# Rework of the seven-product pair multiplication: PSUM-held partial sums, in-place weight combinations, and pairs overlapped through a `then` pipeline

A Trainium2 kernel in Tile, reviewed for correctness before it was run.

## The reference

~~~python
import jax, jax.numpy as jnp
from jax import lax
import numpy as np
D_MODEL = 1024
BATCH = 1
SEQ = 1024
DEPTH = 1
D_CONV = D_MODEL
CONV_A_WIDTH = 3
EXPAND = 2
D_INNER = EXPAND * D_MODEL
HEAD_DIM = 64
N_HEADS = D_INNER // HEAD_DIM
N_GROUPS = 4
D_STATE = 128
SSD_CONV_WIDTH = 4
CHUNK = 128
D_XBC = D_INNER + 2 * N_GROUPS * D_STATE
D_FF = 2816
FFN_CONV_WIDTH = 3
N_IN = 2 * D_MODEL + 3 * D_CONV + D_INNER + D_XBC + N_HEADS
EPS = 1e-5
DT_MIN = 1e-3
DT_MAX = 1e-1
kernel_name = "hybrid_shortconv_ssd_gated_merge_convffn"
def rmsnorm(x, w):
    xf = x.astype(jnp.float32)
    y = xf * lax.rsqrt(jnp.mean(xf * xf, axis=-1, keepdims=True) + EPS)
    return (y * w.astype(jnp.float32)).astype(x.dtype)
def causal_dwconv(x, w):
    k, c = w.shape
    return lax.conv_general_dilated(
        x, w[:, None, :].astype(x.dtype), window_strides=(1,), padding=[(k - 1, 0)],
        dimension_numbers=("NWC", "WIO", "NWC"), feature_group_count=c)
def ssd_chunked_scan(xh, dt, a, bmat, cmat):
    b, s, h, p = xh.shape
    g, n = bmat.shape[-2:]
    j = h // g
    c = s // CHUNK
    x_ = (xh.astype(jnp.float32) * dt[..., None]).reshape(b, c, CHUNK, g, j, p)
    log_a = jnp.moveaxis((dt * a).reshape(b, c, CHUNK, g, j), 2, -1)
    bc = bmat.astype(jnp.float32).reshape(b, c, CHUNK, g, n)
    cc = cmat.astype(jnp.float32).reshape(b, c, CHUNK, g, n)
    a_cum = jnp.cumsum(log_a, axis=-1)
    causal = jnp.tril(jnp.ones((CHUNK, CHUNK), dtype=bool))
    seg = a_cum[..., :, None] - a_cum[..., None, :]
    decay_in = jnp.exp(jnp.where(causal, seg, -jnp.inf))
    cb = jnp.einsum("bclgn,bcsgn->bcgls", cc, bc)
    y_diag = jnp.einsum("bcgjls,bcsgjp->bclgjp", cb[:, :, :, None] * decay_in, x_)
    decay_to_end = jnp.exp(a_cum[..., -1:] - a_cum)
    states = jnp.einsum("bclgn,bcgjl,bclgjp->bcgjpn", bc, decay_to_end, x_)
    chunk_decay = jnp.exp(a_cum[..., -1])
    def step(carry, inp):
        st, dec = inp
        return carry * dec[..., None, None] + st, carry
    init = jnp.zeros((b, g, j, p, n), jnp.float32)
    _, prev = lax.scan(step, init, (jnp.moveaxis(states, 1, 0), jnp.moveaxis(chunk_decay, 1, 0)))
    prev = jnp.moveaxis(prev, 0, 1)
    y_off = jnp.einsum("bclgn,bcgjpn,bcgjl->bclgjp", cc, prev, jnp.exp(a_cum))
    return (y_diag + y_off).reshape(b, s, h, p)
def gated_group_rmsnorm(y, z, w):
    bsz, s, d = y.shape
    yf = (y.astype(jnp.float32) * jax.nn.silu(z.astype(jnp.float32))).reshape(bsz, s, N_GROUPS, d // N_GROUPS)
    yf = yf * lax.rsqrt(jnp.mean(yf * yf, axis=-1, keepdims=True) + EPS)
    return (yf.reshape(bsz, s, d) * w.astype(jnp.float32)).astype(y.dtype)
def hybrid_mixer(u, w_in, conv_a_w, w_a_out, ssd_conv_w, ssd_conv_b, dt_bias, a_log,
                 d_skip, ssd_norm_w, w_s_out, w_o):
    bsz, s, _ = u.shape
    proj = u @ w_in
    sizes = [D_MODEL, D_MODEL, D_CONV, D_CONV, D_CONV, D_INNER, D_XBC, N_HEADS]
    offsets = np.cumsum(sizes)[:-1].tolist()
    gate_a, gate_s, b_a, c_a, v_a, z, xbc, dt_raw = jnp.split(proj, offsets, axis=-1)
    y_a = (b_a * causal_dwconv(c_a * v_a, conv_a_w)) @ w_a_out
    xbc = jax.nn.silu(causal_dwconv(xbc, ssd_conv_w) + ssd_conv_b)
    xs, bs, cs = jnp.split(xbc, [D_INNER, D_INNER + N_GROUPS * D_STATE], axis=-1)
    xh = xs.reshape(bsz, s, N_HEADS, HEAD_DIM)
    dt = jax.nn.softplus(dt_raw.astype(jnp.float32) + dt_bias.astype(jnp.float32))
    a = -jnp.exp(a_log.astype(jnp.float32))
    y = ssd_chunked_scan(xh, dt, a,
                         bs.reshape(bsz, s, N_GROUPS, D_STATE),
                         cs.reshape(bsz, s, N_GROUPS, D_STATE))
    y = y + d_skip.astype(jnp.float32)[:, None] * xh.astype(jnp.float32)
    y = y.reshape(bsz, s, D_INNER).astype(u.dtype)
    y_s = gated_group_rmsnorm(y, z, ssd_norm_w) @ w_s_out
    merged = jax.nn.sigmoid(gate_a) * y_a + jax.nn.sigmoid(gate_s) * y_s
    return merged @ w_o
def conv_gated_mlp(v, w_up, ffn_conv_w, ffn_conv_b, w_down):
    hv = v @ w_up
    h1, h3 = jnp.split(hv, 2, axis=-1)
    h1 = causal_dwconv(h1, ffn_conv_w) + ffn_conv_b
    return (jax.nn.silu(h1) * h3) @ w_down
def setup_inputs(seed: int = 0) -> dict:
    key = jax.random.key(seed)
    ks = jax.random.split(key, 24)
    f32 = jnp.float32
    def nrm(k, shape, scale):
        return jax.random.normal(k, shape, f32) * scale
    dt0 = jnp.exp(jax.random.uniform(ks[9], (DEPTH, N_HEADS), f32)
                  * (np.log(DT_MAX) - np.log(DT_MIN)) + np.log(DT_MIN))
    dt_bias = dt0 + jnp.log(-jnp.expm1(-dt0))
    return {
        "x": nrm(ks[0], (BATCH, SEQ, D_MODEL), 1.0),
        "norm_mix_w": 1.0 + nrm(ks[1], (DEPTH, D_MODEL), 0.02),
        "w_in": nrm(ks[2], (DEPTH, D_MODEL, N_IN), D_MODEL ** -0.5),
        "conv_a_w": nrm(ks[3], (DEPTH, CONV_A_WIDTH, D_CONV), CONV_A_WIDTH ** -0.5),
        "w_a_out": nrm(ks[4], (DEPTH, D_CONV, D_MODEL), D_CONV ** -0.5),
        "ssd_conv_w": nrm(ks[5], (DEPTH, SSD_CONV_WIDTH, D_XBC), SSD_CONV_WIDTH ** -0.5),
        "ssd_conv_b": nrm(ks[6], (DEPTH, D_XBC), 0.02),
        "dt_bias": dt_bias,
        "a_log": jnp.log(jax.random.uniform(ks[7], (DEPTH, N_HEADS), f32, 1.0, 16.0)),
        "d_skip": 1.0 + nrm(ks[8], (DEPTH, N_HEADS), 0.02),
        "ssd_norm_w": 1.0 + nrm(ks[10], (DEPTH, D_INNER), 0.02),
        "w_s_out": nrm(ks[11], (DEPTH, D_INNER, D_MODEL), D_INNER ** -0.5),
        "w_o": nrm(ks[12], (DEPTH, D_MODEL, D_MODEL), D_MODEL ** -0.5),
        "norm_ffn_w": 1.0 + nrm(ks[13], (DEPTH, D_MODEL), 0.02),
        "w_up": nrm(ks[14], (DEPTH, D_MODEL, 2 * D_FF), D_MODEL ** -0.5),
        "ffn_conv_w": nrm(ks[15], (DEPTH, FFN_CONV_WIDTH, D_FF), FFN_CONV_WIDTH ** -0.5),
        "ffn_conv_b": nrm(ks[16], (DEPTH, D_FF), 0.02),
        "w_down": nrm(ks[17], (DEPTH, D_FF, D_MODEL), D_FF ** -0.5),
        "final_norm_w": 1.0 + nrm(ks[18], (D_MODEL,), 0.02),
    }
def reference(x, norm_mix_w, w_in, conv_a_w, w_a_out, ssd_conv_w, ssd_conv_b, dt_bias,
              a_log, d_skip, ssd_norm_w, w_s_out, w_o, norm_ffn_w, w_up, ffn_conv_w,
              ffn_conv_b, w_down, final_norm_w):
    h = x
    for l in range(DEPTH):
        u = rmsnorm(h, norm_mix_w[l])
        h = h + hybrid_mixer(u, w_in[l], conv_a_w[l], w_a_out[l], ssd_conv_w[l], ssd_conv_b[l],
                             dt_bias[l], a_log[l], d_skip[l], ssd_norm_w[l], w_s_out[l], w_o[l])
        v = rmsnorm(h, norm_ffn_w[l])
        h = h + conv_gated_mlp(v, w_up[l], ffn_conv_w[l], ffn_conv_b[l], w_down[l])
    return rmsnorm(h, final_norm_w)
_drawn_inputs = setup_inputs
def setup_inputs(seed=0):
    import zlib
    import numpy as np
    out = dict(_drawn_inputs(seed))
    spreads = {}
    factors = {'ssd_conv_b': 4.161,
     'd_skip': 8.0,
     'ssd_norm_w': 5.981,
     'norm_ffn_w': 4.302,
     'ffn_conv_b': 6.617,
     'final_norm_w': 2.902}
    for name, (base, spread) in spreads.items():
        noise = np.random.default_rng([zlib.crc32(name.encode()), seed]).standard_normal(out[name].shape)
        drawn = base * np.exp(spread * noise) if base else spread * noise
        out[name] = __import__('jax').numpy.asarray(drawn.astype(out[name].dtype))
    for name, factor in factors.items():
        out[name] = (out[name] * factor).astype(out[name].dtype)
    return out
~~~

## The kernel before

This version passed the check below.

Parts that the change does not touch are left out, as marked.

~~~python
from contextlib import ExitStack
import concourse.bass as bass
import concourse.tile as tile
from concourse import mybir
from concourse._compat import with_exitstack
from concourse.masks import make_identity
F32 = mybir.dt.float32
F32R = mybir.dt.float32r
AF = mybir.ActivationFunctionType
ALU = mybir.AluOpType
PSUM = bass.MemoryType.PSUM
DRAM = bass.MemoryType.DRAM
P = 128
SEQ = 1024
DM = 1024
HALF = 512
NK = DM // P
NG = 4
NH = 32
HG = NH // NG
HD = 64
DFF = 2816
NFF = DFF // P
KF = NFF // 2
NCH = SEQ // P
EPS = 1e-5
GA, GS, BA, CA, VA, ZZ, XB, BB, CB = 0, 8, 16, 24, 32, 40, 56, 72, 76
NIN = 80 * P
NRAW, NW, NBIG, NB4, NC2, NT2, NROW = 3, 13, 14, 3, 6, 3, 6
LO_DVE = ("t1", "b22")
NWAT = 1
BEFORE = (
    ("xb", 16), ("z", 0), ("xb", 18), ("z", 2), ("xb", 20), ("xb", 22), ("xb", 0), ("xb", 2),
)
BESIDE = (
    ("xb", 4), ("z", 4), ("xb", 6), ("z", 6), ("ca", 0), ("ca", 1), ("ba", 0),
    ("xb", 8), ("z", 8), ("xb", 10), ("z", 10), ("ca", 2), ("ca", 3), ("ba", 2),
    ("xb", 12), ("z", 12), ("xb", 14), ("z", 14), ("ca", 4), ("ca", 5), ("ba", 4),
    ("ca", 6), ("ca", 7), ("ba", 6), ("gs", 0), ("gs", 2), ("gs", 4), ("gs", 6), ("ga", 6),
)
D0, DSTEP = 11, 6
STAGES = LOAD_M, LOAD_IN, DECAY, TRANS, LOAD_Z, DIAG, SQUARES, NORM = -9, -9, -6, -4, -3, 0, 3, 6
AHEAD = 300
# ... lines 44 to 47 left out
def tile_block(
# ... lines 49 to 51 left out
    norm_mix_w: bass.AP,
    w_in: bass.AP,
    w_dt: bass.AP,
    conv_a_w: bass.AP,
# ... lines 56 to 64 left out
    norm_ffn_w: bass.AP,
    w_up: bass.AP,
    ffn_conv_w: bass.AP,
    ffn_conv_b: bass.AP,
# ... lines 69 to 71 left out
):
    nc = tc.nc
    pe, dve, act, pool, sp = nc.tensor, nc.vector, nc.scalar, nc.gpsimd, nc.sync
    def mkpool(name, bufs, **kw):
        return ctx.enter_context(tc.tile_pool(name=name, bufs=bufs, **kw))
# ... lines 77 to 83 left out
    scm = mixer.enter_context(tc.tile_pool(name="scm", bufs=1))
    cur = {"b4": scm, "n": NB4}
    def big_tile(name, dt=F32, shape=(P, 4, HALF)):
        return big.tile(list(shape), dt, tag="big", name=name, bufs=NBIG)
    def s4(name):
        return scr.tile([P, SEQ + 4], F32, tag="s4", name=name, bufs=3)
    def b4(name, shape=(P, SEQ)):
        return cur["b4"].tile(list(shape), F32, tag="b4", name=name, bufs=cur["n"])
    def extra_tile(name, dt=F32, shape=(P, 4, HALF)):
        return cur["x"].tile(list(shape), dt, tag="x", name=name, bufs=4)
    def c2(name, dt=F32):
        return scr.tile([P, HALF], dt, tag="c2", name=name, bufs=NC2)
    def t2(name):
        return scr.tile([P, HALF], F32, tag="t2", name=name, bufs=NT2)
    def w2(name, dt=F32R):
        return wp.tile([P, HALF], dt, tag="w", name=name, bufs=NW)
    def row(name, w=2 * P):
        return cur["row"].tile([P, w], F32, tag="row", name=name, bufs=NROW)
    def tiny(name, w=1):
        return scr.tile([P, w], F32, tag="tiny", name=name, bufs=12)
    def mm_tile(name):
        return psm.tile([P, HALF], F32, tag="mm", name=name)
    def sd_tile(name):
        return psm.tile([P, HALF], F32, tag="sd", name=name)
    def const(shape, name, src=None):
        t = cst.tile(shape, F32, name=name)
        if src is not None:
            sp.dma_start(t, src)
        return t
    def split(v, hi, lo, eng=None):
        act.copy(hi, v)
        (eng or pool).tensor_tensor(lo, v, f32(hi), op=ALU.subtract)
    def wsplit(v, name, eng=None):
        hi, lo = w2(f"h_{name}"), w2(f"l_{name}")
        split(v, hi, lo, eng)
        return hi, lo
    def load(src, name, pool=None):
        raw = (pool or wp).tile([P, 1024], F32, tag="raw", name=f"raw_{name}", bufs=2 if pool else NRAW)
# ... lines 122 to 130 left out
    pows = []
    def rms_rows(src, wb, name, dst, junk=None):
        ss = tiny(f"ss_{name}")
        act.activation(dst if junk is None else junk, src, AF.Square, accum_out=ss)
# ... lines 135 to 138 left out
        dve.scalar_tensor_tensor(dst, src, r, wb, op0=ALU.mult, op1=ALU.mult)
    def transposed(v, name, f=sd_tile):
        pts = []
        for q in range(2):
            pt = (sd_tile, f)[q](f"pt{q}_{name}")
            for k in range(4):
                kk = 4 * q + k
# ... lines 146 to 148 left out
    COMBOS = ("a11", "a12", "a22", "s1", "s2", "s3", "s4")
    def operand(name, first=True):
        names = COMBOS[:2] if first else COMBOS[2:]
        return {
            c: (big_tile(f"{name}{c}h", F32R), big_tile(f"{name}{c}l", F32R)) for c in names
# ... lines 154 to 158 left out
    def fill_second(A, vts, name, own=None):
        pts, sls, sm = [], [], []
        for v, t in vts:
            pts.append(transposed(v, f"{name}{t}", mm_tile))
            sls.append(slice(t * P, (t + 1) * P))
        def piece(nm, i, f):
            return f(f"{nm}_{name}{vts[i][1]}").rearrange("p (k t) -> p k t", k=4)
        def spare(i, n):
            t = vts[i][0][:, halves[n]] if own is None else own.tile(
                [P, HALF], F32, tag="own", name=f"own{n}_{name}{vts[i][1]}", bufs=4
            )
            return t.rearrange("p (k t) -> p k t", k=4)
        def put(c, i, val, eng=dve):
            split(val, A[c][0][:, :, sls[i]], A[c][1][:, :, sls[i]], eng)
        def whole(c, i, o):
            hi, lo = (f32(t[:, :, sls[i]]) for t in A[c])
            pool.tensor_tensor(o, hi, lo, op=ALU.add)
            return o
        both = range(len(vts))
        a11 = [whole("a11", i, piece("a11", i, c2)) for i in both]
        s1 = [piece("s1", i, c2) for i in both]
        for i in both:
            act.copy(s1[i], pts[i][1])
            dve.tensor_tensor(s1[i], s1[i], pts[i][0], op=ALU.add)
            put("s1", i, s1[i])
        s3 = [spare(i, 0) for i in both]
        for i in both:
            dve.tensor_tensor(s1[i], s1[i], a11[i], op=ALU.subtract)
            put("s2", i, s1[i])
            dve.tensor_tensor(s3[i], a11[i], pts[i][0], op=ALU.subtract)
        a12 = [whole("a12", i, spare(i, 1)) for i in both]
        for i in both:
            put("s3", i, s3[i], pool)
            put("a22", i, pts[i][1])
        for i in both:
            dve.tensor_tensor(a12[i], a12[i], s1[i], op=ALU.subtract)
            put("s4", i, a12[i])
    def product(ps, c, w, start=True, stop=True):
        hi, lo = (t.rearrange("p (k c) -> p k c", k=4) for t in w)
        n = 0
        for wt, ct in ((hi, c[0]), (hi, c[1]), (lo, c[0])):
            for k in range(4):
                pe.matmul(
                    ps, wt[:, k, :], ct[:, k, :],
                    start=(start and n == 0), stop=(stop and n == 11),
                )
                n += 1
    class Pair:
        def __init__(self, A, src1, src2, name, pool=None):
            self.A, self.src2, self.name = A, src2, name
            self.r1 = load(src1, f"1{name}", pool)
        def prod(self, c, v, nm, f=mm_tile):
            name = self.name
            ps = f(f"p{nm}{name}")
            eng = dve if nm in LO_DVE else pool
            product(ps, self.A[c], wsplit(v, f"{nm}{name}", eng))
            tick()
            return ps
        def first(self, d1, late=False):
            self.d1 = d1
            p = self.prod("a11", self.r1[:, :HALF], "b11")
            self.m1 = c2(f"m1{self.name}")
            act.copy(self.m1, p)
            p = self.prod("a12", self.r1[:, HALF:], "b21")
            dve.tensor_tensor(d1[:, :HALF], self.m1, p, op=ALU.add)
            if not late:
                self.operands()
        def operands(self):
            name, b11 = self.name, self.r1[:, :HALF]
            self.r2 = load(self.src2, f"2{name}")
            self.t1, self.t2, self.t3 = (t2(f"t{i}{name}") for i in (1, 2, 3))
            pool.tensor_tensor(self.t1, self.r2[:, :HALF], b11, op=ALU.subtract)
            pool.tensor_tensor(self.t2, self.r2[:, HALF:], self.t1, op=ALU.subtract)
            pool.tensor_tensor(
                self.t3, self.r2[:, HALF:], self.r2[:, :HALF], op=ALU.subtract
            )
        def second(self, d2):
            name, m1, d1 = self.name, self.m1, self.d1
            b21, t1, tb = self.r1[:, HALF:], self.t1, self.t2
            b22 = self.r2[:, HALF:]
            p5 = self.prod("s1", t1, "t1", sd_tile)
            p = self.prod("s2", tb, "t2")
            u2 = c2(f"u2{name}")
            dve.tensor_tensor(u2, m1, p, op=ALU.add)
            p = self.prod("s3", self.t3, "t3")
            u3 = c2(f"u3{name}")
            dve.tensor_tensor(u3, u2, p, op=ALU.add)
            dve.tensor_tensor(u2, u2, p5, op=ALU.add)
            dve.tensor_tensor(d2[:, HALF:], u3, p5, op=ALU.add)
            pool.tensor_tensor(tb, tb, b21, op=ALU.subtract)
            p = self.prod("a22", tb, "t4", sd_tile)
            dve.tensor_tensor(d1[:, HALF:], u3, p, op=ALU.subtract)
            p = self.prod("s4", b22, "b22", sd_tile)
            dve.tensor_tensor(d2[:, :HALF], u2, p, op=ALU.add)
    def pair(A, src1, src2, name, d1, d2):
        p = Pair(A, src1, src2, name)
        p.first(d1)
        p.second(d2)
    slots, clock = {}, [None]
    def tick():
        if clock[0] is not None:
            clock[0] += 1
            for f in slots.pop(clock[0], ()):
                f()
    xd_ = [dram.tile([P, 10, SEQ], F32, name=f"ssd_in{g}") for g in range(NG)]
    tad = dram.tile([P, NK, SEQ], F32, name="tad")
    gad = dram.tile([P, NK, SEQ], F32, name="gad")
    gsd = dram.tile([P, NK, SEQ], F32, name="gsd")
    mad = dram.tile([P, NK, SEQ], F32, name="mad")
    acd = dram.tile([2, P, P], F32, name="acd")
    yd, rd = {}, {}
    for g in range(NG):
        for hf in range(2):
            yd[g, hf] = dram.tile([P, 4, HALF], F32, name=f"yd{g}{hf}")
            rd[g, hf] = dram.tile([HALF], F32, name=f"rd{g}{hf}")
    ead = dram.tile([2, P, P], F32, name="ead")
    ced = dram.tile([P, 2], F32, name="ced")
    hd = dram.tile([NCH, P, DM], F32, name="hd")
    gd = dram.tile([NFF, P, SEQ], F32, name="gd")
    s3d = dram.tile([KF, P, HALF], F32, name="s3d")
    s21d = dram.tile([KF, P, SEQ], F32, name="s21d")
    s4d = dram.tile([KF, P, HALF], F32, name="s4d")
    td = dram.tile([KF, 4, P, HALF], F32, name="td")
    QT = 2 * P
    zeros = const([P, 4], "zeros")
    dve.memset(zeros, 0.0)
    nw = s4("nw_mix")[:, :DM]
    xs = []
    for t in range(0, NCH, 2):
# ... lines 288 to 293 left out
    U = operand("u")
    def u_norm(t):
        rms_rows(xs[t], nw, f"x{t}", xs[t], s4(f"sq{t}")[:, :DM])
    for t in range(4):
        u_norm(t)
        fill_first(U, xs[t], t, f"u{t}")
    rows_ = ExitStack()
    tk = scm.tile([P, 3, 2, 4, NH], F32, name="tk")
    cdb = scm.tile([P, 4, NH, 2], F32, name="cdb")
    tri = scm.tile([P, P], F32, name="tri")
# ... lines 304 to 308 left out
    cur["row"] = rows_.enter_context(tc.tile_pool(name="rowp", bufs=1))
    dt_ps = sd_tile("ps_dt")[:, :QT]
    dt_n = 0
    def dt_weights(v, nm):
        res = []
        for k in range(0, 4, 2):
            hi, lo = (
                w2(f"wdt{nm}{k}{s}")[:, : 2 * 224].rearrange("p (k c) -> p k c", k=2)
                for s in "hl"
            )
# ... lines 319 to 325 left out
    def dt_add(w, c, qs):
        nonlocal dt_n
        for q in qs:
            ts = slice((q % 2) * QT, (q % 2 + 1) * QT)
            for wi, ci in ((0, 0), (0, 1), (1, 0)):
                for k in range(4):
                    pe.matmul(
                        dt_ps, w[k // 2][wi][:, k % 2, 96 - 32 * q : 224 - 32 * q],
                        U[c][ci][:, k, ts], start=(dt_n == 0), stop=(dt_n == 95),
                    )
                    dt_n += 1
    wdt = row("wdt").rearrange("p (k c) -> p k c", k=NK)
    sp.dma_start(wdt, w_dt)
    dt1 = dt_weights(wdt[:, :4, :], "1")
    dt_add(dt1, "a11", (0, 1))
    dt2 = dt_weights(wdt[:, 4:, :], "2")
    dt_add(dt2, "a12", (0, 1))
    wdf = row("wdf").rearrange("p (k c) -> p k c", k=NK)[:, :4, :]
    pool.tensor_tensor(wdf, wdt[:, 4:, :], wdt[:, :4, :], op=ALU.subtract)
    head = []
    U.update(operand("u", False))
    for j in range(0, 4, 2):
        for t in (4 + j, 5 + j):
            u_norm(t)
        fill_second(U, [(xs[t], t - 4) for t in (4 + j, 5 + j)], "u", cur["row"])
        p = Pair(U, w_in[GA + j], w_in[GA + j + 1], f"g{GA + j}", cur["row"])
        p.first(b4(f"gt{j}"), True)
        head.append(p)
    p = Pair(U, w_in[GA + 4], w_in[GA + 5], f"g{GA + 4}")
    p.first(s4("gt4")[:, :SEQ], True)
    head.append(p)
    head[0].operands()
    dt_add(dt1, "s1", (2, 3))
    dt3 = dt_weights(wdf, "3")
    dt_add(dt3, "a22", (2, 3))
    scw = const([P, 24, 4], "scw", ssd_conv_w)
    scb = const([P, 24], "scb", ssd_conv_b)
    dtb = const([P, 1], "dtb", dt_bias)
    nega = const([P, 1], "nega", a_log)
    act.activation(nega, nega, AF.Exp)
    dve.tensor_scalar(nega, nega, -1.0, None, op0=ALU.mult)
    caw = const([P, NK, 3], "caw", conv_a_w)
    fcw = const([P, NFF, 3], "fcw", ffn_conv_w)
    fcb = const([P, NFF], "fcb", ffn_conv_b)
    dsk = const([P, NH // 2], "dsk", d_skip)
    wns = const([P, NH // 2], "wns", ssd_norm_w)
    ones = const([P, P], "ones")
    dve.memset(ones, 1.0)
    def decays(ps):
        zt = row("zt")
        dve.tensor_scalar(zt, ps, dtb, None, op0=ALU.add)
        ee = row("ee")
        act.activation(ee, zt, AF.Abs)
        act.activation(ee, ee, AF.Exp, scale=-1.0)
        s1 = row("s1")
        dve.tensor_scalar(s1, ee, 2.0, None, op0=ALU.add)
        dve.reciprocal(s1, s1)
        dve.tensor_tensor(s1, ee, s1, op=ALU.mult)
        s2 = ee
        dve.tensor_tensor(s2, s1, s1, op=ALU.mult)
        pp = row("pp")
        dve.tensor_scalar(pp, s2, 1.0 / 15, None, op0=ALU.mult)
        for k in (13, 11, 9, 7, 5, 3):
            dve.scalar_tensor_tensor(pp, pp, 1.0 / k, s2, op0=ALU.add, op1=ALU.mult)
        dve.scalar_tensor_tensor(pp, pp, 1.0, s1, op0=ALU.add, op1=ALU.mult)
        dve.tensor_scalar(zt, zt, 0.0, None, op0=ALU.max)
        dtv = s1
        dve.scalar_tensor_tensor(dtv, pp, 2.0, zt, op0=ALU.mult, op1=ALU.add)
        la = zt
        dve.tensor_scalar(la, dtv, nega, None, op0=ALU.mult)
        ac = s2
        for c in range(2):
            cs = slice(c * P, (c + 1) * P)
# ... lines 399 to 401 left out
        na = pp
        dve.tensor_scalar(na, ac, -1.0, None, op0=ALU.mult)
        for c in range(2):
            sp.dma_start(acd[c], na[:, c * P : (c + 1) * P])
        ac3 = ac.rearrange("h (c l) -> h c l", c=2)
        ea = row("ea")
        act.activation(ea, ac, AF.Exp)
        for c in range(2):
            sp.dma_start(ead[c], ea[:, c * P : (c + 1) * P])
        dd = la
        dve.tensor_tensor(
            dd.rearrange("h (c l) -> h c l", c=2),
            ac3[:, :, P - 1 : P].to_broadcast([P, 2, P]), ac3, op=ALU.subtract,
        )
        act.activation(dd, dd, AF.Exp)
# ... lines 417 to 424 left out
        tkf = tk.rearrange("p a c q h -> p (a c q h)")
        for b, arrs in enumerate(((ac, dtv), (dd,))):
            w = len(arrs) * QT
            pt = sd_tile(f"tkp{b}")[:, :w]
            for a, arr in enumerate(arrs):
                for c in range(2):
                    o = (2 * a + c) * P
                    pe.transpose(pt[:, o : o + P], arr[:, c * P : (c + 1) * P], ident)
            act.copy(tkf[:, b * HALF : b * HALF + w], pt)
    def ssd_slot(t):
        return (t // 4, t % 4) if t < 16 else ((t - 16) % 4, 4 + (t - 16) // 4)
    def taps(cv, ci, w, b):
        n = w.shape[1]
        act.activation(
            cv, ci[:, n - 1 : n - 1 + SEQ], AF.Identity, scale=w[:, n - 1 : n], bias=b
        )
        for j in range(n - 1):
            dve.scalar_tensor_tensor(
                cv, ci[:, j : j + SEQ], w[:, j : j + 1], cv, op0=ALU.mult, op1=ALU.add
            )
    def conv4(ci, t):
        cv = b4(f"cv{t}")
        taps(cv, ci, scw[:, t, :], scb[:, t : t + 1])
        act.activation(cv, cv, AF.Silu)
        g, slot = ssd_slot(t)
        act.dma_start(xd_[g][:, slot, :], cv)
    def xbc_pair(t):
        cis = [s4(f"xbc{t + i}") for i in range(2)]
        for ci in cis:
            pool.memset(ci[:, 0:3], 0.0)
        d = [ci[:, 3 : 3 + SEQ] for ci in cis]
        pair(U, w_in[XB + t], w_in[XB + t + 1], f"xb{t}", *d)
        for i in range(2):
            conv4(cis[i], t + i)
    def z_pair(t):
        zs = [b4(f"z{t + i}") for i in range(2)]
        pair(U, w_in[ZZ + t], w_in[ZZ + t + 1], f"z{t}", *zs)
        for i, z in enumerate(zs):
            act.activation(z, z, AF.Silu)
            act.dma_start(xd_[(t + i) // 4][:, 6 + (t + i) % 4, :], z)
    taken = {}
    def ca_pair(i):
        cc = b4(f"cc{i}")
        pr = s4(f"pr{i}")
        pool.memset(pr[:, 0:2], 0.0)
        pv = pr[:, 2 : 2 + SEQ]
        pair(U, w_in[CA + i], w_in[VA + i], f"cv{i}", cc, pv)
        dve.tensor_tensor(pv, pv, cc, op=ALU.mult)
        dve.tensor_scalar(cc, pv, caw[:, i, 2:3], None, op0=ALU.mult)
        for j in range(2):
            dve.scalar_tensor_tensor(
                cc, pr[:, j : j + SEQ], caw[:, i, j : j + 1], cc, op0=ALU.mult, op1=ALU.add
            )
        taken[i] = cc
    def ba_pair(i0):
        bs = [s4(f"ba{i0 + i}")[:, :SEQ] for i in range(2)]
        pair(U, w_in[BA + i0], w_in[BA + i0 + 1], f"ba{i0}", *bs)
        for i in range(2):
            cc = taken.pop(i0 + i)
            dve.tensor_tensor(cc, cc, bs[i], op=ALU.mult)
            sp.dma_start(tad[:, i0 + i, :], cc)
    def gate_pair(b, dst, j):
        gt = [b4(f"gt{b + j + i}") for i in range(2)]
        pair(U, w_in[b + j], w_in[b + j + 1], f"g{b + j}", *gt)
        gates_done(gt, dst, j)
    def gates_done(gts, dst, j):
        for i, gt in enumerate(gts):
            act.activation(gt, gt, AF.Tanh, scale=0.5)
            act.dma_start(dst[:, j + i, :], gt)
    for i, p in enumerate(head):
        if i:
            p.operands()
        d2 = b4(f"gt{2 * i + 1}")
        p.second(d2)
        gates_done((p.d1, d2), gad, 2 * i)
    decays(dt_ps)
    rows_.close()
    ssp = mixer.enter_context(tc.tile_pool(name="ssp", bufs=1))
    def heads(t):
        return t.rearrange("p (h d) -> p h d", h=HG)
    def tiles(t):
        return t.rearrange("p (j l) -> p j l", j=4)
    states, decayed, stats = {}, {}, {}
    def ssd_chunk(s):
        g, c = divmod(s, NCH)
        nm = f"{g}_{c}"
        q, cc = c // 2, c % 2
        hsl = slice(g * HG, (g + 1) * HG)
        ts = slice(c * P, (c + 1) * P)
        hts = slice((c % 4) * P, (c % 4 + 1) * P)
        hq = slice(q * NH + g * HG, q * NH + (g + 1) * HG)
        m = ssp.tile([P, HG, P], F32, tag="m", name=f"m{nm}", bufs=2)
        act.dma_start(m, acd[cc, hq].unsqueeze(0).to_broadcast([P, HG, P]))
        yield
        inp = ssp.tile([P, 6, P], F32, tag="in", name=f"in{nm}", bufs=2)
        act.dma_start(inp, xd_[g][:, 0:6, ts])
        xt, bt, ct = inp[:, 0:4, :], inp[:, 4, :], inp[:, 5, :]
        yield
        for h in range(HG):
            a = tk[:, 0, cc, q, g * HG + h : g * HG + h + 1]
            act.activation(m[:, h, :], m[:, h, :], AF.Relu, bias=a)
        act.activation(m, m, AF.Exp, scale=-1.0)
        yield
        px = sd_tile(f"px{nm}")
        for j in range(4):
            pe.transpose(px[:, j * P : (j + 1) * P], xt[:, j, :], ident)
        pb = sd_tile(f"pb{nm}")[:, :P]
        pe.transpose(pb, bt, ident)
        pc = sd_tile(f"pc{nm}")[:, :P]
        pe.matmul(pc, bt, ct, start=True, stop=True)
        xd = c2(f"xd{nm}")
        dve.tensor_tensor(
            heads(xd), heads(px),
            tk[:, 1, cc, q, hsl].unsqueeze(2).to_broadcast([P, HG, HD]), op=ALU.mult,
        )
        xe = c2(f"xe{nm}")
        for h in range(HG):
            hc = slice(h * HD, (h + 1) * HD)
            act.activation(
                xe[:, hc], px[:, hc], AF.Copy,
                scale=tk[:, 2, cc, q, g * HG + h : g * HG + h + 1],
            )
        pool.tensor_tensor(
            xt, xt, dsk[:, 4 * g : 4 * g + 4].unsqueeze(2).to_broadcast([P, 4, P]), op=ALU.mult,
        )
        bk = ssp.tile([P, P], F32, tag="bk", name=f"bk{nm}", bufs=1)
        act.copy(bk, pb)
        cb = ssp.tile([P, P], F32, tag="cb", name=f"cb{nm}", bufs=1)
        dve.tensor_tensor(cb, pc, tri, op=ALU.mult)
# ... lines 554 to 562 left out
        zt = ssp.tile([P, 4, P], F32, tag="z", name=f"zt{nm}", bufs=2)
# ... lines 564 to 587 left out
        if c < NCH - 1:
            if st is None:
                st = states[g] = ssp.tile([P, HALF], F32, tag="st", name=f"st{g}", bufs=1)
# ... lines 591 to 593 left out
        if c < NCH - 2:
            q1, c1 = (c + 1) // 2, (c + 1) % 2
            decayed[g] = sn = ssp.tile([P, HALF], F32, tag="sn", name=f"sn{nm}", bufs=1)
# ... lines 597 to 606 left out
        sums = ssp.tile([P, P], F32, tag="ss", name=f"ss{nm}", bufs=1)
        dve.tensor_tensor(sums, sq[:, :P], sq[:, P : 2 * P], op=ALU.add)
        yield
        pn = sd_tile(f"pn{nm}")[:, :1]
        pe.matmul(pn, sums, ones[:, :1], start=True, stop=True)
        rs = tiny(f"yss{nm}")
        dve.tensor_scalar(rs, pn, 1.0 / HALF, EPS, op0=ALU.mult, op1=ALU.add)
        if c % 4 == 0:
            stats[g, c // 4] = tiny(f"yr{nm}", 4)
        r = stats[g, c // 4]
        pool.tensor_tensor(r[:, c % 4 : c % 4 + 1], rs, nhalf, op=ALU.pow)
        if c % 4 == 3:
            pr = sd_tile(f"pr{nm}")[:4, :P]
            pe.transpose(pr, r, ident)
            rr = ssp.tile([P, P], F32, tag="ss", name=f"rr{nm}", bufs=1)
            act.copy(rr[:4, :], pr)
            sp.dma_start(rd[g, c // 4].rearrange("(c p) -> c p", c=4), rr[:4, :])
        yield
    def at(n, f):
        slots.setdefault(n, []).append(f)
    NS = NG * NCH
    for s in range(NS):
        d = D0 + DSTEP * s
        ch = ssd_chunk(s)
        for o in STAGES:
            at(d + o, lambda ch=ch: next(ch))
    def run(kind, i):
        if kind == "xb":
            xbc_pair(i)
        elif kind == "z":
            z_pair(i)
        elif kind == "ca":
            ca_pair(i)
        elif kind == "ba":
            ba_pair(i)
        else:
            gate_pair(*((GA, gad) if kind == "ga" else (GS, gsd)), i)
    for item in BEFORE:
        run(*item)
    clock[0] = 0
    for item in BESIDE:
        run(*item)
    while slots:
        tick()
    clock[0] = None
    mixer.close()
    late = ExitStack()
    cur["x"] = late.enter_context(tc.tile_pool(name="scx", bufs=1))
    def sub(o, p, q, eng=dve):
        eng.tensor_tensor(o, p, q, op=ALU.subtract)
    def add(o, p, q, eng=dve):
        eng.tensor_tensor(o, p, q, op=ALU.add)
    def w_sums(k):
        r, r2 = (s4(f"wd{f}{k}")[:, :SEQ] for f in range(2))
        for f, t in enumerate((r, r2)):
            sp.dma_start(t, w_down[f * KF + k])
        b11, b12 = (r[:, h] for h in halves)
        b21, b22 = (r2[:, h] for h in halves)
        sub(b11, b12, b11)
        sub(b12, b22, b12, pool)
        sub(b22, b22, b11)
        sub(b21, b22, b21, pool)
        for i, t in enumerate((b11, b22, b12, b21)):
            sp.dma_start(td[k, i], t)
    def ta_half(hf, res):
        for q in range(2):
            new = extra_tile if hf and q else big_tile
            hi, lo = new(f"tah{hf}{q}", F32R), new(f"tal{hf}{q}", F32R)
            res.append((hi, lo))
            tt = (extra_tile if hf else big_tile)(f"ta{hf}{q}")
            for k in range(0, 4, 2):
                ks = slice(k, k + 2)
                sp.dma_start(tt[:, ks, :], tad[:, 4 * q + k : 4 * q + k + 2, halves[hf]])
                split(tt[:, ks, :], hi[:, ks, :], lo[:, ks, :], dve)
                yield
    def y_a(hf, ta, beside):
        sl = halves[hf]
        for j in range(NK):
            raw = load(w_a_out[j], f"wa{hf}{j}")
            ps = mm_tile(f"ya{hf}{j}")
            for q in range(2):
                w = wsplit(raw[:, halves[q]], f"wa{hf}{j}{q}", pool if q else dve)
                product(ps, ta[q], w, start=q == 0, stop=q == 1)
            gh = t2(f"ga{hf}{j}")
            sp.dma_start(gh, gad[:, j, sl])
            dve.scalar_tensor_tensor(gh, gh, 1.0, ps, op0=ALU.add, op1=ALU.mult)
            sp.dma_start(mad[:, j, sl], gh)
            beside(j)
    def y_half(hf, res):
        for g in range(NG):
            rb = c2(f"rb{hf}{g}")
            sp.dma_start(
                rb,
                rd[g, hf].unsqueeze(0).to_broadcast([P, HALF]),
            )
            hi, lo = big_tile(f"yh{hf}{g}", F32R), big_tile(f"yl{hf}{g}", F32R)
            res.append((hi, lo))
            yt = (extra_tile if hf else big_tile)(f"y{hf}{g}")
            sp.dma_start(yt, yd[g, hf])
            for j in range(0, 4, 2):
                raw = yt[:, j : j + 2, :]
# ... lines 708 to 713 left out
                yield
    def s_out(hf, ys, beside):
        sl = halves[hf]
        mg = []
        for q in range(2):
            new = extra_tile if hf and q else big_tile
            mg.append((new(f"mh{hf}{q}", F32R), new(f"ml{hf}{q}", F32R)))
        for j in range(NK):
            ps = mm_tile(f"so{hf}{j}")
            for kk in range(2):
                raw = load(w_s_out[kk * NK + j], f"ws{hf}{j}{kk}")
                for i in range(2):
                    g = 2 * kk + i
                    w = wsplit(raw[:, halves[i]], f"ws{hf}{j}{g}", pool if i else dve)
                    product(ps, ys[g], w, start=g == 0, stop=g == NG - 1)
            gs, ma = c2(f"gs{hf}{j}"), c2(f"ma{hf}{j}")
            sp.dma_start(gs, gsd[:, j, sl])
            sp.dma_start(ma, mad[:, j, sl])
            dve.scalar_tensor_tensor(gs, gs, 1.0, ps, op0=ALU.add, op1=ALU.mult)
            dve.tensor_tensor(gs, gs, ma, op=ALU.add)
            hi, lo = mg[j // 4]
# ... lines 735 to 737 left out
    hs = {}
    nwf = s4("nw_ffn")[:, :DM]
    sp.dma_start(nwf, norm_ffn_w.unsqueeze(0).to_broadcast([P, DM]))
    def out_proj(mg, t0, nt, parts=(0, 1)):
        for n in parts:
            ns = slice(n * HALF, (n + 1) * HALF)
            pss = [(sd_tile if n == 1 and nt == 4 else mm_tile)(f"wo{n}{t0 + t}") for t in range(nt)]
            for kp in range(4):
                raw = load(w_o[4 * n + kp], f"wo{n}{t0}{kp}")
# ... lines 747 to 763 left out
            for t in range(nt):
                ht = hs[t0 + t][:, ns]
                dve.scalar_tensor_tensor(ht, pss[t], 0.5, ht, op0=ALU.mult, op1=ALU.add)
    def load_x(hf):
        for tp in range(2):
            t0 = 4 * hf + 2 * tp
            ht = extra_tile(f"h{t0}", shape=(P, 2, DM))
            sp.dma_start(ht, x[t0 * P : (t0 + 2) * P, :].rearrange("(t p) c -> p t c", t=2))
            hs[t0], hs[t0 + 1] = ht[:, 0, :], ht[:, 1, :]
    def v_norm(t):
# ... lines 774 to 776 left out
        for n in range(2):
            act.activation(c2(f"vq{t}{n}"), v[:, halves[n]], AF.Square, accum_out=ss[n])
        rs = tiny(f"rs_v{t}")
        add(rs, ss[0], ss[1])
# ... lines 781 to 789 left out
    def beside(*gens):
        return lambda j: [next(g, None) for g in gens]
    sums = all_sums()
    ta0, ta1, ys0, ys1 = [], [], [], []
# ... lines 794 to 805 left out
    V = operand("v")
    mg = s_out(1, ys1, fill_beside)
    load_x(1)
    V.update(operand("v", False))
    out_proj(mg, 4, 2)
    vs = [(v_norm(t), t - 4) for t in (4, 5)]
    out_proj(mg, 6, 2, (0,))
    fill_second(V, vs, "v")
    out_proj(mg, 6, 2, (1,))
    cis, ffn = {}, {}
    def ffn_first(i, late=False):
        cis[i] = ci = s4(f"fci{i}")
        pool.memset(ci[:, 0:2], 0.0)
        ffn[i] = Pair(V, w_up[i], w_up[NFF + i], f"up{i}")
        ffn[i].first(ci[:, 2 : 2 + SEQ], late)
    vs = [(v_norm(t), t - 4) for t in (6, 7)]
    ffn_first(0, True)
    with tc.issue_after(pows[-1].ins):
        ffn[0].operands()
    fill_second(V, vs, "v")
    ffn_first(1)
    late.close()
    scf = mkpool("scf", 1)
    cur.update(b4=scf, n=NB4 + 1)
    def side(name, src):
        t = scf.tile([P, SEQ], F32, tag="side", name=name, bufs=2)
        sp.dma_start(t, src)
        return t
    def g_sums(i, cv, free):
        a, b = (cv[:, h] for h in halves)
        if i < KF:
            s3 = free[:, :HALF]
            sub(s3, a, b)
            sp.dma_start(s3d[i], s3)
            return
        k = i - KF
        gk = side(f"gk{k}", gd[k])
        s2, s1 = (gk[:, h] for h in halves)
        add(s1, s1, b)
        sub(s2, s1, s2)
        sp.dma_start(s21d[k], gk)
        s4t = free[:, :HALF]
        sub(s4t, a, s2, pool)
        sp.dma_start(s4d[k], s4t)
    for i in range(NFF):
        if i >= 2:
            ffn_first(i)
        ci = cis.pop(i)
        h3 = b4(f"h3_{i}")
        ffn.pop(i).second(h3)
        cv = b4(f"fcv{i}")
        taps(cv, ci, fcw[:, i, :], fcb[:, i : i + 1])
        act.activation(cv, cv, AF.Silu)
        dve.tensor_tensor(cv, cv, h3, op=ALU.mult)
        sp.dma_start(gd[i], cv)
        g_sums(i, cv, h3)
    nwo = s4("nw_out")[:, :DM]
    sp.dma_start(nwo, final_norm_w.unsqueeze(0).to_broadcast([P, DM]))
    def mms(ps, t, k, aa, bb):
        ts = slice(t * P, (t + 1) * P)
        pe.matmul(ps, aa[0][:, ts], bb[0], start=k == 0, stop=False)
        pe.matmul(ps, aa[0][:, ts], bb[1], start=False, stop=False)
        pe.matmul(ps, aa[1][:, ts], bb[0], start=False, stop=k == KF - 1)
    def operands(name, srcs):
        n = 2 * len(srcs)
        hi = big_tile(f"{name}h", F32R, (P, n, HALF))
        lo = big_tile(f"{name}l", F32R, (P, n, HALF))
        for j, pr in enumerate(srcs):
            raw = wp.tile([P, 2, HALF], F32, tag="raw", name=f"{name}r{j}", bufs=NRAW)
            for x in range(2):
                sp.dma_start(raw[:, x, :], pr[x])
            js = slice(2 * j, 2 * j + 2)
            act.copy(hi[:, js, :], raw)
            if j == 0:
                sub(lo[:, js, :], raw, f32(hi[:, js, :]))
            else:
                for x, eng in ((0, dve), (1, pool)):
                    sub(lo[:, 2 * j + x, :], raw[:, x, :], f32(hi[:, 2 * j + x, :]), eng)
        return [
            tuple((hi[:, j + x, :], lo[:, j + x, :]) for x in range(2)) for j in range(0, n, 2)
        ]
    def sweep(name, srcs, nprod, late, done, ahead, beside=None):
        banks = [
            [f(f"{name}{i}{t}") for i, f in zip(range(nprod), (mm_tile, sd_tile))]
            for t in range(4)
        ]
        held = []
        for k in range(KF):
            with tc.high_priority(offset=ahead):
                ops = operands(f"{name}{k}", srcs(k))
            if k < KF - late:
                for t in range(4):
                    for i in range(nprod):
                        mms(banks[t][i], t, k, *ops[i])
            else:
                held.append((k, ops))
            if beside is not None:
                beside(k)
        for t in range(4):
            for k, ops in held:
                for i in range(nprod):
                    mms(banks[t][i], t, k, *ops[i])
            done(t, *banks[t])
    def rows_pair(t0):
        rt = big_tile(f"r{t0}", shape=(P, 2, DM))
# ... lines 911 to 924 left out
    def wd(f, k, n):
        return w_down[f * KF + k][:, halves[n]]
    def ga(f, k, h):
        return gd[f * KF + k][:, halves[h]]
    rows = []
# ... lines 930 to 980 left out
def layout(inputs):
# ... lines 982 to 990 left out
    return {
# ... lines 992 to 999 left out
        "dt_bias": np.tile(a["dt_bias"][0], 4)[:, None],
        "a_log": np.tile(a["a_log"][0], 4)[:, None],
# ... lines 1002 to 1012 left out
def kernel(**inputs):
# ... lines 1014 to 1020 left out
    for name, a in layout(inputs).items():
        a = np.ascontiguousarray(a)
        arrays[f"in_{name}"] = a
        args.append(
            nc.dram_tensor(f"in_{name}", a.shape, mybir.dt.from_np(a.dtype), kind="ExternalInput").ap()
        )
    args.append(nc.dram_tensor("out_0", (SEQ, DM), F32, kind="ExternalOutput").ap())
# ... lines 1028 to 1032 left out
~~~

## The change

The change keeps the running sums of each seven-product pair in PSUM. `s2`, `s3` and `a22` accumulate onto the `a11` product in one bank and `s4` accumulates onto `s1` in another, so several vector adds become copies. The weight combinations are formed in place in the raw weight tiles, so two `t2` buffers pay for a fourth raw buffer. `then` interleaves the last two products of one pair with the first products of the next, and each pair's epilogue becomes a `done` callback, so that TensorE always has independent work.

~~~diff
--- before.py
+++ after.py
@@ -25,9 +25,9 @@
 NCH = SEQ // P
 EPS = 1e-5
 GA, GS, BA, CA, VA, ZZ, XB, BB, CB = 0, 8, 16, 24, 32, 40, 56, 72, 76
 NIN = 80 * P
-NRAW, NW, NBIG, NB4, NC2, NT2, NROW = 3, 13, 14, 3, 6, 3, 6
+NRAW, NW, NBIG, NB4, NC2, NT2, NROW = 4, 13, 14, 3, 6, 1, 6
 LO_DVE = ("t1", "b22")
 NWAT = 1
 BEFORE = (
     ("xb", 16), ("z", 0), ("xb", 18), ("z", 2), ("xb", 20), ("xb", 22), ("xb", 0), ("xb", 2),
@@ -192,69 +192,96 @@
             put("a22", i, pts[i][1])
         for i in both:
             dve.tensor_tensor(a12[i], a12[i], s1[i], op=ALU.subtract)
             put("s4", i, a12[i])
-    def product(ps, c, w, start=True, stop=True):
+    def product(ps, c, w, start=True, stop=True, held=False):
         hi, lo = (t.rearrange("p (k c) -> p k c", k=4) for t in w)
         n = 0
         for wt, ct in ((hi, c[0]), (hi, c[1]), (lo, c[0])):
             for k in range(4):
                 pe.matmul(
                     ps, wt[:, k, :], ct[:, k, :],
-                    start=(start and n == 0), stop=(stop and n == 11),
+                    start=(start and n == 0), stop=(stop and n == 11), skip_group_check=held,
                 )
                 n += 1
     class Pair:
-        def __init__(self, A, src1, src2, name, pool=None):
+        def __init__(self, A, src1, src2, name, d1, d2=None, done=None, pool=None):
             self.A, self.src2, self.name = A, src2, name
+            self.d1, self.d2, self.done = d1, d2, done
             self.r1 = load(src1, f"1{name}", pool)
-        def prod(self, c, v, nm, f=mm_tile):
+            self.started = False
+        def prod(self, c, v, nm, ps=None):
             name = self.name
-            ps = f(f"p{nm}{name}")
+            new = ps is None
+            if new:
+                ps = mm_tile(f"p{nm}{name}")
             eng = dve if nm in LO_DVE else pool
-            product(ps, self.A[c], wsplit(v, f"{nm}{name}", eng))
+            product(ps, self.A[c], wsplit(v, f"{nm}{name}", eng), new, held=True)
             tick()
             return ps
-        def first(self, d1, late=False):
-            self.d1 = d1
+        def first(self, late=False, hold=True):
+            self.started = True
             p = self.prod("a11", self.r1[:, :HALF], "b11")
             self.m1 = c2(f"m1{self.name}")
             act.copy(self.m1, p)
+            self.hold, self.u = hold, p if hold else None
             p = self.prod("a12", self.r1[:, HALF:], "b21")
-            dve.tensor_tensor(d1[:, :HALF], self.m1, p, op=ALU.add)
+            dve.tensor_tensor(self.d1[:, :HALF], self.m1, p, op=ALU.add)
             if not late:
                 self.operands()
         def operands(self):
-            name, b11 = self.name, self.r1[:, :HALF]
-            self.r2 = load(self.src2, f"2{name}")
-            self.t1, self.t2, self.t3 = (t2(f"t{i}{name}") for i in (1, 2, 3))
-            pool.tensor_tensor(self.t1, self.r2[:, :HALF], b11, op=ALU.subtract)
-            pool.tensor_tensor(self.t2, self.r2[:, HALF:], self.t1, op=ALU.subtract)
-            pool.tensor_tensor(
-                self.t3, self.r2[:, HALF:], self.r2[:, :HALF], op=ALU.subtract
-            )
-        def second(self, d2):
-            name, m1, d1 = self.name, self.m1, self.d1
-            b21, t1, tb = self.r1[:, HALF:], self.t1, self.t2
-            b22 = self.r2[:, HALF:]
-            p5 = self.prod("s1", t1, "t1", sd_tile)
-            p = self.prod("s2", tb, "t2")
-            u2 = c2(f"u2{name}")
-            dve.tensor_tensor(u2, m1, p, op=ALU.add)
-            p = self.prod("s3", self.t3, "t3")
-            u3 = c2(f"u3{name}")
-            dve.tensor_tensor(u3, u2, p, op=ALU.add)
-            dve.tensor_tensor(u2, u2, p5, op=ALU.add)
-            dve.tensor_tensor(d2[:, HALF:], u3, p5, op=ALU.add)
-            pool.tensor_tensor(tb, tb, b21, op=ALU.subtract)
-            p = self.prod("a22", tb, "t4", sd_tile)
-            dve.tensor_tensor(d1[:, HALF:], u3, p, op=ALU.subtract)
-            p = self.prod("s4", b22, "b22", sd_tile)
-            dve.tensor_tensor(d2[:, :HALF], u2, p, op=ALU.add)
-    def pair(A, src1, src2, name, d1, d2):
-        p = Pair(A, src1, src2, name)
-        p.first(d1)
-        p.second(d2)
+            name = self.name
+            r1, r2 = self.r1, load(self.src2, f"2{name}")
+            (b11, b21), (b12, b22) = ([r[:, h] for h in halves] for r in (r1, r2))
+            self.t1, self.t2, self.t3, self.t4, self.b22 = b11, t2(f"t2{name}"), b12, b21, b22
+            pool.tensor_tensor(self.t1, b12, b11, op=ALU.subtract)
+            pool.tensor_tensor(self.t2, b22, self.t1, op=ALU.subtract)
+            pool.tensor_tensor(self.t3, b22, b12, op=ALU.subtract)
+            pool.tensor_tensor(self.t4, b21, self.t2, op=ALU.subtract)
+        def so_far(self, o):
+            if self.hold:
+                act.copy(o, self.u)
+            else:
+                dve.tensor_tensor(o, self.m1, self.u, op=ALU.add)
+        def s2(self):
+            self.u = self.prod("s2", self.t2, "t2", self.u)
+            self.u2 = c2(f"u2{self.name}")
+            self.so_far(self.u2)
+        def s1(self):
+            self.v = self.prod("s1", self.t1, "t1")
+        def s3(self):
+            self.prod("s3", self.t3, "t3", self.u)
+            u3 = c2(f"u3{self.name}")
+            self.so_far(u3)
+            dve.tensor_tensor(self.d2[:, HALF:], u3, self.v, op=ALU.add)
+        def a22(self):
+            self.prod("a22", self.t4, "t4", self.u)
+            self.so_far(self.d1[:, HALF:])
+        def s4(self):
+            self.prod("s4", self.b22, "b22", self.v)
+            dve.tensor_tensor(self.d2[:, :HALF], self.u2, self.v, op=ALU.add)
+            self.done()
+    last = [None]
+    def then(p):
+        q, last[0] = last[0], p
+        if p is None:
+            q.a22()
+            q.s4()
+        elif p.started:
+            p.s2()
+            if q is not None:
+                q.a22()
+            p.s1()
+            if q is not None:
+                q.s4()
+            p.s3()
+        else:
+            p.first()
+            q.a22()
+            p.s2()
+            q.s4()
+            p.s1()
+            p.s3()
     slots, clock = {}, [None]
     def tick():
         if clock[0] is not None:
             clock[0] += 1
@@ -347,13 +374,13 @@
     for j in range(0, 4, 2):
         for t in (4 + j, 5 + j):
             u_norm(t)
         fill_second(U, [(xs[t], t - 4) for t in (4 + j, 5 + j)], "u", cur["row"])
-        p = Pair(U, w_in[GA + j], w_in[GA + j + 1], f"g{GA + j}", cur["row"])
-        p.first(b4(f"gt{j}"), True)
+        p = Pair(U, w_in[GA + j], w_in[GA + j + 1], f"g{GA + j}", b4(f"gt{j}"), pool=cur["row"])
+        p.first(True, False)
         head.append(p)
-    p = Pair(U, w_in[GA + 4], w_in[GA + 5], f"g{GA + 4}")
-    p.first(s4("gt4")[:, :SEQ], True)
+    p = Pair(U, w_in[GA + 4], w_in[GA + 5], f"g{GA + 4}", s4("gt4")[:, :SEQ])
+    p.first(True, False)
     head.append(p)
     head[0].operands()
     dt_add(dt1, "s1", (2, 3))
     dt3 = dt_weights(wdf, "3")
@@ -452,52 +479,57 @@
         cis = [s4(f"xbc{t + i}") for i in range(2)]
         for ci in cis:
             pool.memset(ci[:, 0:3], 0.0)
         d = [ci[:, 3 : 3 + SEQ] for ci in cis]
-        pair(U, w_in[XB + t], w_in[XB + t + 1], f"xb{t}", *d)
-        for i in range(2):
-            conv4(cis[i], t + i)
+        def done():
+            for i in range(2):
+                conv4(cis[i], t + i)
+        then(Pair(U, w_in[XB + t], w_in[XB + t + 1], f"xb{t}", *d, done))
     def z_pair(t):
         zs = [b4(f"z{t + i}") for i in range(2)]
-        pair(U, w_in[ZZ + t], w_in[ZZ + t + 1], f"z{t}", *zs)
-        for i, z in enumerate(zs):
-            act.activation(z, z, AF.Silu)
-            act.dma_start(xd_[(t + i) // 4][:, 6 + (t + i) % 4, :], z)
+        def done():
+            for i, z in enumerate(zs):
+                act.activation(z, z, AF.Silu)
+                act.dma_start(xd_[(t + i) // 4][:, 6 + (t + i) % 4, :], z)
+        then(Pair(U, w_in[ZZ + t], w_in[ZZ + t + 1], f"z{t}", *zs, done))
     taken = {}
     def ca_pair(i):
         cc = b4(f"cc{i}")
         pr = s4(f"pr{i}")
         pool.memset(pr[:, 0:2], 0.0)
         pv = pr[:, 2 : 2 + SEQ]
-        pair(U, w_in[CA + i], w_in[VA + i], f"cv{i}", cc, pv)
-        dve.tensor_tensor(pv, pv, cc, op=ALU.mult)
-        dve.tensor_scalar(cc, pv, caw[:, i, 2:3], None, op0=ALU.mult)
-        for j in range(2):
-            dve.scalar_tensor_tensor(
-                cc, pr[:, j : j + SEQ], caw[:, i, j : j + 1], cc, op0=ALU.mult, op1=ALU.add
-            )
-        taken[i] = cc
+        def done():
+            dve.tensor_tensor(pv, pv, cc, op=ALU.mult)
+            dve.tensor_scalar(cc, pv, caw[:, i, 2:3], None, op0=ALU.mult)
+            for j in range(2):
+                dve.scalar_tensor_tensor(
+                    cc, pr[:, j : j + SEQ], caw[:, i, j : j + 1], cc, op0=ALU.mult, op1=ALU.add
+                )
+            taken[i] = cc
+        then(Pair(U, w_in[CA + i], w_in[VA + i], f"cv{i}", cc, pv, done))
     def ba_pair(i0):
         bs = [s4(f"ba{i0 + i}")[:, :SEQ] for i in range(2)]
-        pair(U, w_in[BA + i0], w_in[BA + i0 + 1], f"ba{i0}", *bs)
-        for i in range(2):
-            cc = taken.pop(i0 + i)
-            dve.tensor_tensor(cc, cc, bs[i], op=ALU.mult)
-            sp.dma_start(tad[:, i0 + i, :], cc)
+        def done():
+            for i in range(2):
+                cc = taken.pop(i0 + i)
+                dve.tensor_tensor(cc, cc, bs[i], op=ALU.mult)
+                sp.dma_start(tad[:, i0 + i, :], cc)
+        then(Pair(U, w_in[BA + i0], w_in[BA + i0 + 1], f"ba{i0}", *bs, done))
     def gate_pair(b, dst, j):
         gt = [b4(f"gt{b + j + i}") for i in range(2)]
-        pair(U, w_in[b + j], w_in[b + j + 1], f"g{b + j}", *gt)
-        gates_done(gt, dst, j)
+        then(Pair(
+            U, w_in[b + j], w_in[b + j + 1], f"g{b + j}", *gt, lambda: gates_done(gt, dst, j)
+        ))
     def gates_done(gts, dst, j):
         for i, gt in enumerate(gts):
             act.activation(gt, gt, AF.Tanh, scale=0.5)
             act.dma_start(dst[:, j + i, :], gt)
     for i, p in enumerate(head):
         if i:
             p.operands()
-        d2 = b4(f"gt{2 * i + 1}")
-        p.second(d2)
-        gates_done((p.d1, d2), gad, 2 * i)
+        p.d2 = b4(f"gt{2 * i + 1}")
+        p.done = lambda p=p, i=i: gates_done((p.d1, p.d2), gad, 2 * i)
+        then(p)
     decays(dt_ps)
     rows_.close()
     ssp = mixer.enter_context(tc.tile_pool(name="ssp", bufs=1))
     def heads(t):
@@ -645,8 +677,9 @@
         run(*item)
     clock[0] = 0
     for item in BESIDE:
         run(*item)
+    then(None)
     while slots:
         tick()
     clock[0] = None
     mixer.close()
@@ -686,9 +719,9 @@
             ps = mm_tile(f"ya{hf}{j}")
             for q in range(2):
                 w = wsplit(raw[:, halves[q]], f"wa{hf}{j}{q}", pool if q else dve)
                 product(ps, ta[q], w, start=q == 0, stop=q == 1)
-            gh = t2(f"ga{hf}{j}")
+            gh = c2(f"ga{hf}{j}")
             sp.dma_start(gh, gad[:, j, sl])
             dve.scalar_tensor_tensor(gh, gh, 1.0, ps, op0=ALU.add, op1=ALU.mult)
             sp.dma_start(mad[:, j, sl], gh)
             beside(j)
@@ -815,10 +848,11 @@
     cis, ffn = {}, {}
     def ffn_first(i, late=False):
         cis[i] = ci = s4(f"fci{i}")
         pool.memset(ci[:, 0:2], 0.0)
-        ffn[i] = Pair(V, w_up[i], w_up[NFF + i], f"up{i}")
-        ffn[i].first(ci[:, 2 : 2 + SEQ], late)
+        ffn[i] = Pair(V, w_up[i], w_up[NFF + i], f"up{i}", ci[:, 2 : 2 + SEQ])
+        if i < 2:
+            ffn[i].first(late, False)
     vs = [(v_norm(t), t - 4) for t in (6, 7)]
     ffn_first(0, True)
     with tc.issue_after(pows[-1].ins):
         ffn[0].operands()
@@ -846,20 +880,23 @@
         sp.dma_start(s21d[k], gk)
         s4t = free[:, :HALF]
         sub(s4t, a, s2, pool)
         sp.dma_start(s4d[k], s4t)
-    for i in range(NFF):
-        if i >= 2:
-            ffn_first(i)
-        ci = cis.pop(i)
-        h3 = b4(f"h3_{i}")
-        ffn.pop(i).second(h3)
+    def ffn_done(i):
+        ci, h3 = cis.pop(i), ffn.pop(i).d2
         cv = b4(f"fcv{i}")
         taps(cv, ci, fcw[:, i, :], fcb[:, i : i + 1])
         act.activation(cv, cv, AF.Silu)
         dve.tensor_tensor(cv, cv, h3, op=ALU.mult)
         sp.dma_start(gd[i], cv)
         g_sums(i, cv, h3)
+    for i in range(NFF):
+        if i >= 2:
+            ffn_first(i)
+        ffn[i].d2 = b4(f"h3_{i}")
+        ffn[i].done = lambda i=i: ffn_done(i)
+        then(ffn[i])
+    then(None)
     nwo = s4("nw_out")[:, :DM]
     sp.dma_start(nwo, final_norm_w.unsqueeze(0).to_broadcast([P, DM]))
     def mms(ps, t, k, aa, bb):
         ts = slice(t * P, (t + 1) * P)
~~~

## The check

The check is the build for the chip, then a run in the instruction-level simulator with its race detector on. The run must end, and the outputs must be finite and agree with the reference within bounds. The ways it can end:

A. it passes
B. a data race: two accesses to the same memory (SBUF, PSUM or DRAM) that nothing orders, a PSUM bank conflict among them
C. a semaphore race: a wait that different increments can meet, or an increment or clear that is not ordered with a wait and can change what the wait sees
D. deadlock or hang: instructions wait on each other for ever, whether the build finds the cycle, the simulator stops, or the run times out
E. NaN or inf turns up in an output or on the way
F. wrong values: finite, but they differ from the reference by more than the check allows
G. a read of memory that was never written or still holds another tile's data, or an access out of bounds
H. the build refuses the kernel: no space, an operand or instruction that the hardware rules do not allow, or a check of the builder such as low-precision accumulation
I. the chip stops the program with an error

## The review, before the run

**Algebra.** `t4` is now `b21 - t2`, where the old code formed `t2 - b21` and subtracted the product, so adding is right. `u` passes through m1+s2, then +s3, then +a22. `v` is s1, read for `d2[:, HALF:]` before s4 is added. With `hold=False`, `m1` is added at each readout. Safe.

**PSUM bits.** `start=new` clears the bank once. Later groups use `start=False` with one tile per bank, so they accumulate. The readout between groups is an ordinary dependency, and `skip_group_check` allows the reopened group. Safe.

**mm slots.** `sweep` implies four. The worst point is `p.first()` with q.u, q.v, p.u and p's b21 product live, which makes four. `p.v` comes after one of them is freed. Safe.

**raw slots.** q.r1, q.r2, p.r1 and p.r2 make four, equal to `NRAW`. Head pairs 0 and 1 keep r1 in the row pool. Head 1's `a22` runs inside `then(head[2])`, before `rows_.close()`. Head 2's r1 is in `wp`. Safe.

**t2, one slot.** `ffn_first(1)` forms its `t2` while pair 0's is live. It waits for `ffn[0].s2`, which needs nothing from it. The old version had the same wait with three tiles and three slots.

**c2, b4, s4.** Holding three `m1`, one `u2` and one `u3` in the head reaches five of six, then drains. For consecutive `xb` pairs the second `ci` memset waits for the previous conv; only `p.s3` needs it, and that follows `q.s4`. The `ca`/`ba` run peaks at three `b4` and three `s4`. No cycle found.

**SBUF space.** One more raw tile costs 4 KiB per partition and two fewer `t2` tiles return 4 KiB. Neutral.

**Trace order of `xd_` writes and reads.** This place deserves the least trust. Tile orders accesses in the order the code issues them, so a load issued before its store reads the old contents. The SSD stages are fired by `tick()` counts, and `done` now comes later.

- `BEFORE` ends with `("xb", 2)`. Formerly both its `conv4` calls had been issued before `clock[0] = 0`.
- Now `then` leaves that pair in `last[0]` with `a22`, `s4` and `done` outstanding, and the clock starts anyway.
- The first `BESIDE` item, `("xb", 4)`, issues `p.first()` (ticks 1 and 2), `q.a22()` (3), `p.s2()` (4) and `q.s4()` (5). `done` follows tick 5.
- Chunk 0 has `d = D0 = 11`, and `LOAD_M, LOAD_IN` are both -9, so both run at tick 2. `D0` is unchanged.
- That stage issues `act.dma_start(inp, xd_[g][:, 0:6, ts])` with g = 0 and tokens 0 to 127.
- `ssd_slot(2)` and `ssd_slot(3)` are (0, 2) and (0, 3). Those slots are written only by xb2's `conv4`, issued three ticks later.

The load therefore takes two of its six slots from DRAM that nothing has written. The later store is merely ordered behind the load, so no race is reported. Slots 0, 1, 4 and 5 were written earlier, so the tile as a whole looks initialised to the builder.

The simulator fills such bytes with NaN. They enter `px`, `xd`, `xe` and the state of heads 4 to 7, and from there the group-0 norm and every output row.

Other deadlines hold. Chunk 1 loads at tick 8. Group 1 loads at tick 50 and its last conv is issued in the mid-20s. Group 2 loads at 98 and group 3 at 146, both with ample margin. Chunk 0's z load at tick 8 reads z0 and z2, finished in `BEFORE`. The end is covered by `then(None)`, and `while slots: tick()` drains the rest.

The remaining doubt is the label: the never-written read is the first wrong event, though the report may be worded as NaN.

A 0.06, B 0.01, C 0.01, D 0.05, E 0.34, F 0.03, G 0.46, H 0.03, I 0.01

Forecast: G

## The result

The version produced NaN or inf.

~~~text
NonfiniteError: ssd_in0_84 has 32768 nan elements, 33.33333333333333%
~~~

## The repair

A later version passed the same check. Against the failing version:

~~~diff
--- before.py
+++ after.py
@@ -24,27 +24,27 @@
 KF = NFF // 2
 NCH = SEQ // P
 EPS = 1e-5
 GA, GS, BA, CA, VA, ZZ, XB, BB, CB = 0, 8, 16, 24, 32, 40, 56, 72, 76
 NIN = 80 * P
 NRAW, NW, NBIG, NB4, NC2, NT2, NROW = 4, 13, 14, 3, 6, 1, 6
 LO_DVE = ("t1", "b22")
 NWAT = 1
 BEFORE = (
-    ("xb", 16), ("z", 0), ("xb", 18), ("z", 2), ("xb", 20), ("xb", 22), ("xb", 0), ("xb", 2),
+    ("xb", 16), ("z", 0), ("xb", 20), ("xb", 0), ("z", 2), ("xb", 2),
 )
 BESIDE = (
-    ("xb", 4), ("z", 4), ("xb", 6), ("z", 6), ("ca", 0), ("ca", 1), ("ba", 0),
+    ("xb", 18), ("z", 4), ("xb", 4), ("z", 6), ("xb", 6), ("xb", 22), ("ca", 0), ("ca", 1), ("ba", 0),
     ("xb", 8), ("z", 8), ("xb", 10), ("z", 10), ("ca", 2), ("ca", 3), ("ba", 2),
     ("xb", 12), ("z", 12), ("xb", 14), ("z", 14), ("ca", 4), ("ca", 5), ("ba", 4),
     ("ca", 6), ("ca", 7), ("ba", 6), ("gs", 0), ("gs", 2), ("gs", 4), ("gs", 6), ("ga", 6),
 )
-D0, DSTEP = 11, 6
+D0, DSTEP = 17, 6
 STAGES = LOAD_M, LOAD_IN, DECAY, TRANS, LOAD_Z, DIAG, SQUARES, NORM = -9, -9, -6, -4, -3, 0, 3, 6
 AHEAD = 300
 LATE, LATE4, FIN4 = 2, 4, 2
 def f32(ap):
     return ap.bitcast(F32)
 @with_exitstack
 def tile_block(
     ctx: ExitStack,
     tc: tile.TileContext,
~~~

## Which parts matter

Each of these was run through the same check:

- only the part of the repair at lines 33 to 36 (from `("xb", 16), ("z", 0), ("xb", 18), ("z", 2), ("xb", 20), ("xb", 22), ("`) of the failing version: produced NaN or inf, as before
- only the part of the repair at lines 41 to 41 (from `D0, DSTEP = 11, 6`) of the failing version: passed the check

## Why

**The fault.** `then` issues a pair's last two products and its `done` callback only while the next pair is being issued, or at `then(None)`. The SSD stages still fire at the tick numbers set for the old order, where a pair was complete before its helper returned. The two constants that meet are `D0, DSTEP = 11, 6` and `LOAD_IN` = -9.

**The order of events, in code order:**

1. `BEFORE` ends with `("xb", 2)`. When `run` returns, that pair sits in `last[0]` with `a22`, `s4` and `done` not yet issued.
2. `clock[0] = 0` starts the count. The first `BESIDE` item is `("xb", 4)`, and `then` calls `p.first()`. Its two products make ticks 1 and 2.
3. Chunk 0 has `d` = 11, so `LOAD_M` and `LOAD_IN` both fall on tick 2. The tick issues `act.dma_start(inp, xd_[g][:, 0:6, ts])` with g = 0 and tokens 0 to 127.
4. `q.a22()` makes tick 3, `p.s2()` tick 4 and `q.s4()` tick 5. Only after tick 5 does `self.done()` run `conv4` for tiles 2 and 3, which `ssd_slot` sends to slots (0, 2) and (0, 3).

Dependencies follow the traced order, so the store waits for the load and the load waits for nothing in those two slots. No race arises. The load reads DRAM that was never written, which the simulator fills with NaN.

**The message agrees exactly.** The load covers 128 × 6 × 128 = 98304 elements. Two missing slots hold 128 × 2 × 128 = 32768, which is one third: "32768 nan elements, 33.33333333333333%". The tensor `ssd_in0_84` carries the name of `xd_[0]`. Chunk 1 loads at tick 8, after the stores, so chunk 0 is the one.

**The repair.** `D0, DSTEP = 17, 6` moves chunk 0's load to tick 17 - 9 = 8, three ticks after `done`. The store is now issued first and the load depends on it. This is a cure, since the data really is there before it is read. The run with this line alone passed.

The reordering of `BEFORE` and `BESIDE` has nothing to do with the fault. The new `BEFORE` still ends with `("xb", 2)`, so with `D0` at 11 the load still falls on tick 2 and `done` after tick 5. That part alone failed as before. It moves `("xb", 18)` and `("xb", 22)`, which hold slots of groups 2 and 3 only, behind the start of the clock.

The code suggests that any `D0` of 15 or more would clear this load. At 14 the stage fires on tick 5, inside `prod`, which comes before `self.done()` in `s4`. Neither value was run.

**Not settled.** Whether the new lists gain time is not shown.

## On a chip

Harm is likely on a chip too, since the load is issued ahead of the stores that should feed it: heads 4 to 7 of the first 128 tokens would start from whatever bytes lay in that DRAM, and the carried state would spread the error to later chunks. This rests on the code's order of issue. Nothing shown says what unwritten DRAM holds on the chip, so the values may be finite and wrong without any error.

## The review in hindsight

The review named the cause and chose another letter. It counted the ticks: "`LOAD_M, LOAD_IN` are both -9, so both run at tick 2", against "`done` follows tick 5". That gave two of six slots unwritten, and the message's 32768 NaN elements, one third of the load, confirm it to the element. The deciding step was to ask when `done` is issued relative to `clock[0] = 0`, a line the change does not touch.

The flaw is in the choice of letter. The review wrote "The simulator fills such bytes with NaN" and still took G, on the argument that "the never-written read is the first wrong event". The unwritten part of `ssd_in0` reads as NaN, so a check for nonfinite values at the load speaks first, and that is E. The review's own sentence that the other slots "were written earlier, so the tile as a whole looks initialised to the builder" argued only against a refusal of the read by the builder.

Its account of the NaN's path through `px` and the state follows from the code but was not tested: the tensor named in the message is the DRAM tile itself, so the run appears to have ended at the load.

## What to carry to other kernels

When a change defers a producer's final store into a later call, recount every consumer that is scheduled by a fixed number rather than by the data. Work out the step at which the store is issued and the step at which the first load is issued, especially where the counter starts with one item still pending. A framework that orders accesses by issue order will protect a load issued too early from the later store, so the fault shows as unwritten or older data and not as a race. In this simulator, never-written DRAM shows up as NaN.
